# Two-layer decoder: attention, gated linear attention, spatial gating and gated FFNs

A Trainium2 kernel in raw Bass, and a series of changes to it. Each change is traced through the code, then its result is given.

The kernel holds the activations in SBUF as 128-partition tiles and runs one instruction stream per engine, ordered only by explicit semaphores. The sync engine loads weight tiles, GpSimd splits them into high and low halves, and the tensor engine projects into eight PSUM banks that `slot2(r)` hands out as four two-bank slots. A loop over `NBP` pairs computes gated linear attention in chunks of 64. A loop over head pairs then computes softmax attention, in which the Vector engine adds the score table and takes the extreme, the Activation engine exponentiates and copies transposed tiles into `a_pt`, and the tensor engine multiplies them with the values. Output projections, two feed-forward blocks and a spatial gating unit follow, with counted waits guarding each reuse of a bank or buffer.

## The inputs

The reference program's inputs, by name, type and shape:

~~~text
x: float32 [1, 1024, 1024]
positions: int32 [1, 1024]
norm_mix: float32 [2, 1024]
norm_ffn: float32 [2, 1024]
w_in_ab: float32 [1, 1024, 3088]
w_gate_up: float32 [1, 16, 256]
b_gate_up: float32 [1, 256]
g_out_b: float32 [1, 128]
w_out_ab: float32 [1, 1024, 1024]
w_in_c: float32 [1, 1024, 2048]
g_sgu: float32 [1, 1024]
w_spatial: float32 [1, 8, 128, 128]
b_spatial: float32 [1, 8, 128]
w_out_c: float32 [1, 1024, 1024]
w_up: float32 [2, 1024, 5632]
conv_w: float32 [2, 3, 5632]
conv_b: float32 [2, 5632]
w_down: float32 [2, 2816, 1024]
norm_final: float32 [1024]
~~~

## The kernel

This version passes the check below. Parts that the changes do not touch are left out, as marked.

~~~python
from contextlib import ExitStack
import numpy as np
import concourse.bass as bass
from concourse import mybir
F32 = mybir.dt.float32
F32R = mybir.dt.float32r
I32 = mybir.dt.int32
U32 = mybir.dt.uint32
ALU = mybir.AluOpType
ACT = mybir.ActivationFunctionType
P = 128
D = 1024
S = 1024
HALF = 512
KT = D // P
ST = S // P
NHP = 4
NBP = 2
CH = 64
NCH = S // CH
FT = 2816 // P
NBLK = FT // 2
ROT = 16
THETA = 500000.0
EPS = 1e-6
A_SCALE = 0.125
TAU = 16.0
NEG = -1e30
BRANCHES = ((128, 1), (512, 4), (2048, 16))
QA, KA, VA, QB, KB, VB, RB = 0, 4, 8, 12, 14, 16, 20
C_ID, C_U, C_TRIL, C_M64, C_INV, C_SGN, C_N = 0, 128, 256, 384, 512, 513, 514
G_MIX0, G_MIX1, G_FFN0, G_FFN1, G_FIN, G_SGU, G_OUT, G_N = 0, 8, 16, 24, 32, 40, 48, 49
TWO_PI = 2.0 * np.pi
PI_PARTS = []
# ... lines 35 to 41 left out
MAGIC = 12582912.0
# ... lines 43 to 62 left out
def build(nc, xT, pos, consts, logmul, gains, wgu, bgu, wgl, w_in, w_out, w_u, w_v, w_outc, wsT, bsp,
          w_up, w_dn, conv, outT):
    with ExitStack() as ctx:
        arena = -(-nc.sbuf_base // 64) * 64
        def sb(name, kb, shape, dt=F32):
            return nc.alloc_sbuf_tensor_at(name, shape, dt, offset=arena + int(kb * 1024))
        def sem(name):
            return ctx.enter_context(nc.semaphore(name))
        act_hi = sb("act_hi", 0, [P, KT, S], F32R)
        act_lo = sb("act_lo", 32, [P, KT, S], F32R)
        w_hi = sb("w_hi", 64, [P, 4, 1024], F32R)
        w_lo = sb("w_lo", 80, [P, 4, 1024], F32R)
        w_raw = sb("w_raw", 96, [P, 2, 1024])
        x = sb("x", 104, [P, KT, S])
        rstd = sb("rstd", 168, [P, S])
        sq = sb("sq", 172, [P, 2, S])
        acc = sb("acc", 180, [P, S])
        cst = sb("cst", 200, [P, C_N])
        gain = sb("gain", 202.25, [P, G_N])
        ones = sb("ones", 202.5, [P, P])
        cw = sb("cw", 203, [P, 2, 2 * FT, 4])
        tiny = sb("tiny", 204.5, [P, 64])
        carry = sb("carry", 204.75, [P, 4])
        g_hi = sb("g_hi", 136, [P, 4, S], F32R)
        g_lo = sb("g_lo", 152, [P, 4, S], F32R)
        fz = sb("fz", 184, [P, 2, S])
        fc = sb("fc", 192, [P, 2, S])
        oT = sb("oT", 136, [P, KT, S])
        vs = sb("vs", 136, [P, KT, ST, P])
        cz = sb("cz", 184, [P, 2, S])
        bspb = sb("bspb", 192, [P, KT * P])
        wst = sb("wst", 196, [P, KT, P])
        ropeC = sb("ropeC", 184, [P, S])
        ropeS = sb("ropeS", 188, [P, S])
        lmul = sb("lmul", 192, [P, S])
        glT = sb("glT", 196, [P, S])
# ... lines 99 to 123 left out
        ps = ctx.enter_context(nc.psum_tensor("ps", [P, 8, HALF], F32))
        def slot2(r):
            b = 2 * (r % 4)
            return ps[:, b:b + 2, :].rearrange("p b n -> p (b n)")
# ... lines 128 to 152 left out
        N_B = 0
        N_A = N_B + 6 * NBP
        N_WO = N_A + 3 * NHP
        N_F0 = N_WO + KT
        FFN_TILES = 3 * FT
        N_V = N_F0 + FFN_TILES
        N_CU = N_V + 8
        N_WOC = N_CU + KT
# ... lines 161 to 176 left out
        B = Bsem()
# ... lines 178 to 194 left out
        A = Asem()
        class Osem:
            def __init__(self, name):
                self.hi = sem(name + "_hi")
                self.lo = sem(name + "_lo")
                self.added = sem(name + "_added")
        WO, WOC = Osem("wo"), Osem("woc")
# ... lines 202 to 226 left out
        C = Csem()
# ... lines 228 to 230 left out
        R_A = 6 * NBP
        R_WO = R_A + 3 * NHP
        R_F0 = R_WO + KT
        FFN_RESULTS = 4 * NBLK + KT * NBLK
        R_V = R_F0 + FFN_RESULTS
        R_CU = R_V + 2 * ST
        R_WOC = R_CU + KT
# ... lines 238 to 240 left out
        def _(sp):
            def plain(n, src):
                if n >= 2:
                    sp.wait_ge(s_wsplit, n - 1)
                sp.dma_start(w_raw[:, n % 2, :], src).then_inc(s_wdma[n % 2], 16)
            def looped(base, per, i, t, src):
                sp.wait_ge(s_wsplit, i * per + (base + t - 1))
                sp.dma_start(w_raw[:, (base + t) % 2, :], src).then_inc(s_wdma[(base + t) % 2], 16)
            sp.dma_start(cst[:], consts).then_inc(s_cst, 16)
            sp.dma_start(gain[:], gains).then_inc(s_cst, 16)
            sp.dma_start(cw[:], conv).then_inc(s_cst, 16)
            for k in range(KT):
                sp.dma_start(x[:, k, :], xT[k]).then_inc(s_x[k], 16)
                if k == 1:
                    sp.dma_start(wgl_raw[:], wgl).then_inc(s_wglr, 16)
            sp.dma_start(pos_i[:], pos.partition_broadcast(P)).then_inc(s_tab, 16)
            sp.dma_start(lmul[:], logmul).then_inc(s_tab, 16)
            sp.dma_start(wgu_sb[0:16, :], wgu).then_inc(s_tab, 16)
            sp.dma_start(wgu_sb[16:17, :], bgu).then_inc(s_tab, 16)
            for bp in range(NBP):
                for t, blk in enumerate((KB + bp, QB + bp, VB + 2 * bp, VB + 2 * bp + 1, RB + 2 * bp, RB + 2 * bp + 1)):
                    plain(N_B + 6 * bp + t, w_in[blk])
            for hp in range(NHP):
                for t, blk in enumerate((VA + hp, KA + hp, QA + hp)):
                    plain(N_A + 3 * hp + t, w_in[blk])
            for m in range(KT):
                plain(N_WO + m, w_out[m])
            def ffn(base, layer):
                for t in range(4):
                    plain(base + t, w_up[layer, t])
                with sp.Fori(0, NBLK - 1) as i:
                    for t in range(4):
                        looped(base + 4, 6, i, t, w_up[layer, bass.ds(i * 4 + (4 + t), 1)].rearrange("a p n -> p (a n)"))
                    for t in range(2):
                        looped(base + 4, 6, i, 4 + t, w_dn[layer, bass.ds(i * 2 + t, 1)].rearrange("a p n -> p (a n)"))
                for t in range(2):
                    plain(base + FFN_TILES - 2 + t, w_dn[layer, FT - 2 + t])
            ffn(N_F0, 0)
            for t in range(8):
                plain(N_V + t, w_v[t])
                if t == 0:
                    sp.wait_ge(f0.glo, FT)
                    sp.dma_start(bspb[:], bsp.partition_broadcast(P)).then_inc(s_cmx, 16)
                    sp.dma_start(wst[:], wsT).then_inc(s_cmx, 16)
            for m in range(KT):
                plain(N_CU + m, w_u[m])
            for m in range(KT):
                plain(N_WOC + m, w_outc[m])
            ffn(N_F1, 1)
            for k in range(KT):
                sp.wait_ge(s_fin, k + 1)
                sp.dma_start(outT[k], x[:, k, :]).then_inc(s_out, 16)
            sp.wait_ge(s_out, 16 * KT)
        @block.gpsimd
        def _(pool):
            def split(parity, loaded, slot, done, *free):
                pool.wait_ge(s_wdma[parity], loaded)
                for s_free, count in free:
                    pool.wait_ge(s_free, count)
                pool.tensor_tensor(tiny[:, 62:63], w_raw[:, parity, 0:1], w_raw[:, parity, 0:1], ALU.mult)
                pool.tensor_scalar(w_hi[:, slot, :], w_raw[:, parity, :], 1.0, None, ALU.mult).then_inc(s_whi, 1)
                pool.wait_ge(s_whi, done)
                pool.tensor_tensor(w_lo[:, slot, :], w_raw[:, parity, :], w_hi[:, slot, :].bitcast(F32),
                                   ALU.subtract).then_inc(s_wsplit, 1)
            def plain(n, slot, *free):
                split(n % 2, 16 * (n // 2 + 1), slot, n + 2, *free)
            def looped(n0, i, per, slot, *free):
                split(n0 % 2, i * (8 * per) + 16 * (n0 // 2 + 1), slot, i * per + (n0 + 2), *free)
            pool.wait_ge(s_wglr, 16)
            pool.tensor_scalar(wgl_hi[:], wgl_raw[:], 1.0, None, ALU.mult).then_inc(s_whi, 1)
            pool.wait_ge(s_whi, 1)
            pool.tensor_tensor(wgl_lo[:], wgl_raw[:], wgl_hi[:].bitcast(F32), ALU.subtract).then_inc(s_wgl, 1)
            plain(0, 0)
            plain(1, 1)
            with pool.Fori(0, (N_F0 - 2) // 2) as i:
                for t in range(2):
                    looped(2 + t, i, 2, t, (s_proj, i * 2 + (t + 1)))
            def ffn(base, res):
                for t in range(4):
                    plain(base + t, t, (s_proj, res - 1 if t == 0 else res))
                with pool.Fori(0, NBLK - 1) as i:
                    for t in range(4):
                        looped(base + 4 + t, i, 6, t % 2, (s_proj, i * 12 + (res + t + (1 if t < 2 else 3))))
                    for t in range(2):
                        looped(base + 8 + t, i, 6, 2 + t, (s_proj, i * 12 + (res + 4)))
                for t in range(2):
                    plain(base + FFN_TILES - 2 + t, 2 + t, (s_proj, res + FFN_RESULTS - KT))
            ffn(N_F0, R_F0)
            for t in range(4):
                plain(N_V + t, t, (s_proj, R_V - KT if t < 2 else R_V))
            for t in range(4):
                plain(N_V + 4 + t, t, (C.slot, t + 1) if t < 3 else (s_proj, R_V + ST))
            for m in range(KT):
                plain(N_CU + m, m % 2, (C.slot, 4 + m) if m < 2 else (s_proj, R_CU + m - 1))
            plain(N_WOC, 0, (s_proj, R_WOC - 1))
            plain(N_WOC + 1, 1, (s_proj, R_WOC))
            with pool.Fori(0, (KT - 2) // 2) as i:
                for t in range(2):
                    looped(N_WOC + 2 + t, i, 2, t, (s_proj, i * 2 + (R_WOC + t + 1)))
            ffn(N_F1, R_F1)
        def kv_col(c):
            return (c % 2) * HALF + (c // 2) * 256
        def groups_before(u):
            return sum(1 if v % 8 < 4 else 2 for v in range(u))
        @block.tensor
        def _(pe):
# ... lines 347 to 359 left out
            def project(out, slot, split_done, lo_sem=None):
                pe.wait_ge(s_wsplit, split_done)
                for k in range(KT):
                    if lo_sem is not None:
                        pe.wait_ge(lo_sem, k + 1)
                    ins = cross(out, act_hi[:, k, :], act_lo[:, k, :], w_hi[:, slot, k * P:(k + 1) * P],
                                w_lo[:, slot, k * P:(k + 1) * P], k, k == 0, k == KT - 1)
                ins.then_inc(s_proj, 1)
            def sum_squares(norm, out):
                pe.wait_ge(norm.acc, KT)
                for h in range(2):
                    ins = pe.matmul(out[:, h * HALF:(h + 1) * HALF], ones[:], acc[:, h * HALF:(h + 1) * HALF],
                                    start=True, stop=True)
                ins.then_inc(norm.sum, 1)
            pe.wait_ge(s_wgl, 1)
            out = ps[0:16, 0:2, :].rearrange("p b n -> p (b n)")
            for k in range(KT):
                pe.wait_ge(norms[0].lo, k + 1)
                ins = cross(out, act_hi[:, k, :], act_lo[:, k, :], wgl_hi[:, k, :], wgl_lo[:, k, :], k, k == 0, k == KT - 1)
            ins.then_inc(B.gl, 1)
            pe.wait_ge(s_setup, 1)
            sum_squares(norms[0], slot2(1))
            with pe.Fori(0, NBP) as i:
                def need(r):
                    if r == 0:
                        pe.wait_ge(B.free, i * 15 + 1)
                    elif 4 <= r < 14:
                        pe.wait_ge(B.free, i * 15 + (r - 2))
                    elif 14 <= r < 18:
                        pe.wait_ge(B.state, i * 31 + min(8 * (r - 13) + 1, 31))
                    elif r >= 18:
                        pe.wait_ge(B.free, i * 15 + (r - 6))
                def proj(r, t):
                    need(r)
                    project(slot2(r), t % 2, i * 6 + (N_B + t + 1))
                pe.wait_ge(norms[0].var, 1)
                proj(0, 0)
                proj(1, 1)
                need(2)
                pe.wait_ge(B.free, 1)
                pe.wait_ge(s_tab, 16 * 4)
                for st in range(ST):
                    ins = pe.matmul(slot2(2)[:, st * P:(st + 1) * P], glT[0:17, st * P:(st + 1) * P],
                                    wgu_sb[0:17, bass.ts(i, P)], start=True, stop=True)
                ins.then_inc(B.ready, 1)
                proj(3, 2)
# ... lines 406 to 417 left out
                for h in range(2):
                    need(7 + h)
                    pe.wait_ge(B.free, i * 15 + (1 + (4 if h == 0 else 6)))
                    for st in range(ST):
                        ins = pe.transpose(slot2(7 + h)[:, st * P:(st + 1) * P], b_vt[:, h, st * P:(st + 1) * P], ident)
# ... lines 423 to 436 left out
                for h in range(2):
                    need(15 + h)
                    rows = slice(64 * h, 64 * h + 64)
                    for st in range(ST):
                        cols = slice(st * P, (st + 1) * P)
                        ins = pe.matmul(slot2(15 + h)[:, cols], b_k[rows, cols], b_q[rows, cols], start=True, stop=True)
                    ins.then_inc(B.ready, 1)
                pe.wait_ge(B.state, i * 31 + 31)
                for h in range(2):
                    need(17 + h)
                    pe.wait_ge(B.free, i * 15 + (13 + h))
                    rows = slice(64 * h, 64 * h + 64)
                    out = slot2(17 + h)
                    att = b_att if h == 0 else b_cum
                    for st in range(ST):
                        pe.matmul(out[:, st * P:(st + 1) * P], b_vn[:, st, h * P:(h + 1) * P], att[:, st * P:(st + 1) * P],
                                  start=True, stop=True, skip_group_check=True)
                        for n in (2 * st, 2 * st + 1):
                            ins = pe.matmul(out[:, n * CH:(n + 1) * CH], b_st[rows, n, :], b_qe[rows, n * CH:(n + 1) * CH],
                                            start=False, stop=True, skip_group_check=True)
                    ins.then_inc(B.ready, 1)
                for h in range(2):
                    need(19 + h)
                    pe.wait_ge(B.osq, i * 6 + 3 * h + 1)
                    for c in range(2):
                        ins = pe.matmul(slot2(19 + h)[:, c * HALF:(c + 1) * HALF], ones[:], b_v[:, c * HALF:(c + 1) * HALF],
                                        start=True, stop=True)
                    ins.then_inc(B.ready, 1)
                pe.wait_ge(B.o, i * 14 + 9)
            pe.wait_ge(B.free, 15 * NBP + 1)
            with pe.Fori(0, NHP // 2) as i:
                for e in range(2):
                    def at(per, c):
                        return i * (2 * per) + (per * e + c)
                    def proj(t, bank):
                        out = ps[:, bank:bank + 2, :].rearrange("p b n -> p (b n)")
                        project(out, (N_A + 3 * e + t) % 2, i * 6 + (N_A + 3 * e + t + 1))
                    proj(0, 0)
                    proj(1, 2)
                    pe.wait_ge(A.free, at(1, 1))
                    for st in range(ST):
                        ins = pe.transpose(slot2(2)[:, st * P:(st + 1) * P], a_vt[:, st * P:(st + 1) * P], ident)
                    ins.then_inc(A.ready, 1)
                    proj(2, 0)
                    def scores(u):
                        h, qt = u // 8, u % 8
                        rows = slice(64 * h, 64 * h + 64)
                        if u == 0:
                            pe.wait_ge(A.k, at(1, 1))
                            pe.wait_ge(A.q, at(1, 1))
                        if u == 1:
                            pe.wait_ge(A.vn, at(1, 1))
                        if u >= 2:
                            pe.wait_ge(A.max, at(16, u - 1))
                        out = slot2(1 + u % 2)
                        keys = (qt + 1) * P
                        for c in range(0, keys, HALF):
                            n = min(HALF, keys - c)
                            ins = pe.matmul(out[:, c:c + n], a_q[rows, qt * P:(qt + 1) * P], a_k[rows, c:c + n],
                                            start=True, stop=True)
                        ins.then_inc(A.s, 1)
                    scores(0)
                    scores(1)
                    for u in range(16):
                        h, qt = u // 8, u % 8
                        pe.wait_ge(A.p, at(16, u + 1))
                        for gi, g0 in enumerate(range(0, qt + 1, 4)):
                            g = groups_before(u) + gi
                            if g >= 2:
                                pe.wait_ge(A.ptf, at(24, g - 1))
                            for kt in range(g0, min(g0 + 4, qt + 1)):
                                ins = pe.transpose(ps[:, g % 2, (kt - g0) * P:(kt - g0 + 1) * P],
                                                   a_s[:, u % 2, kt * P:(kt + 1) * P], ident)
                            ins.then_inc(A.pt, 1)
                        if u + 2 < 16:
                            scores(u + 2)
                        pe.wait_ge(A.ptf, at(24, groups_before(u + 1)))
                        ob = u // 4
                        if u % 4 == 0 and ob >= 2:
                            pe.wait_ge(A.of, at(4, ob - 1))
                        for kt in range(qt + 1):
                            ins = pe.matmul(ps[64 * h:64 * h + 64, 6 + ob % 2, (qt % 4) * P:(qt % 4 + 1) * P],
                                            a_vn[:, kt, 64 * h:64 * h + 64], a_pt[:, u % 2, kt * P:(kt + 1) * P],
                                            start=(kt == 0), stop=(kt == qt))
                        ins.then_inc(A.pv, 1)
            def residual(O, base, before):
                before()
                for m in range(KT):
                    if m >= 4:
                        pe.wait_ge(O.added, m - 3)
                    project(slot2(m), (base + m) % 2, base + m + 1, O.lo if m == 0 else None)
            def before_wo():
                pe.wait_ge(A.of, 4 * NHP)
                pe.wait_ge(A.max, 16 * NHP)
                pe.wait_ge(A.ptf, 24 * NHP)
            residual(WO, N_WO, before_wo)
            def ffn(F, base, norm, prev):
                pe.wait_ge(prev.added, KT)
                def up(r, t, slot, split_done, lo_sem=None):
                    project(slot2(r), slot, split_done, lo_sem)
# ... lines 537 to 565 left out
            F_TOTAL = 4 + 12 * (NBLK - 1) + 8
# ... lines 567 to 599 left out
            def c_u(r, m):
                if r >= 4:
                    pe.wait_ge(C.free, r - 3)
                project(slot2(r), (N_CU + m) % 2, N_CU + m + 1)
# ... lines 604 to 609 left out
            for g in range(KT):
                r = 2 + g
                if r >= 4:
                    pe.wait_ge(C.free, r - 3)
                for n in range(ST):
                    ins = pe.matmul(slot2(r)[:, n * P:(n + 1) * P], vs[:, g, n, :], wst[:, g, :], start=True, stop=True)
                ins.then_inc(C.ready, 1)
            for m in range(2, KT):
                c_u(8 + m, m)
            residual(WOC, N_WOC, lambda: pe.wait_ge(C.free, 16))
            ffn(f1, N_F1, norms[3], WOC)
            pe.wait_ge(f1.free, F_TOTAL)
            sum_squares(norms[4], slot2(0))
        @block.vector
        def _(dve):
            def carry_wait(j):
                dve.memset(carry[:, j:j + 1], 0.0)
            def norm_rstd(norm, psum):
                dve.wait_ge(norm.sum, 1)
                v, t = sq[:, 0, :], sq[:, 1, :]
                dve.tensor_scalar(v, psum, 1.0 / D, EPS, ALU.mult, ALU.add).then_inc(norm.var, 1)
                dve.wait_ge(norm.exp, 1)
                dve.scalar_tensor_tensor(t, v, -0.5, rstd[:], ALU.mult, ALU.mult).then_inc(norm.var, 1)
                dve.wait_ge(norm.var, 2)
                dve.tensor_tensor(v, t, rstd[:], ALU.mult).then_inc(norm.var, 1)
                dve.wait_ge(norm.var, 3)
                dve.scalar_tensor_tensor(rstd[:], v, 1.5, rstd[:], ALU.add, ALU.mult).then_inc(norm.rstd, 1)
            def accumulate(norm, k):
                dve.wait_ge(norm.sq, k + 1)
                if k:
                    dve.wait_ge(norm.acc, k)
                if k == 0:
                    dve.tensor_copy(acc[:], sq[:, 0, :]).then_inc(norm.acc, 1)
                else:
                    dve.tensor_tensor(acc[:], acc[:], sq[:, k % 2, :], ALU.add).then_inc(norm.acc, 1)
            def act_low(norm, k):
                dve.wait_ge(norm.hi, k + 1)
                dve.scalar_tensor_tensor(act_lo[:, k, :], x[:, k, :], gain[:, norm.col + k:norm.col + k + 1],
                                         act_hi[:, k, :].bitcast(F32), ALU.mult, ALU.subtract).then_inc(norm.lo, 1)
# ... lines 649 to 660 left out
            def step(ins):
                ins.then_inc(s_rope_v, 1)
                n_v[0] += 1
                dve.wait_ge(s_rope_v, n_v[0])
# ... lines 665 to 673 left out
            step(dve.scalar_tensor_tensor(ropeC[:], r_r[:], -2.0, r_r[:], ALU.mult, ALU.mult))
            dve.scalar_tensor_tensor(ropeC[:], ropeC[:], 1.0, rstd[:], ALU.add, ALU.mult).then_inc(s_rope_v, 1)
            dve.scalar_tensor_tensor(ropeS[:], ropeS[:], cst[:, C_SGN:C_SGN + 1], rstd[:], ALU.mult,
                                     ALU.mult).then_inc(s_rope_v, 1)
            n_v[0] += 2
            rope_done = n_v[0]
            with dve.Fori(0, NBP) as i:
                weights = (0, 1, 3, 5, 9, 14)
                def ready(r):
                    if r in weights:
                        dve.wait_ge(s_proj, i * 6 + (weights.index(r) + 1))
                    else:
                        dve.wait_ge(B.ready, i * 15 + (r + 1 - sum(w < r for w in weights)))
                def chunks(t):
                    return t.rearrange("p (n c) -> p n c", c=CH)
                def at(t, c):
                    return chunks(t)[:, :, c:c + 1].to_broadcast([P, NCH, CH])
                ready(0)
# ... lines 692 to 705 left out
                dve.wait_ge(B.free, i * 15 + 6)
                dve.tensor_tensor(chunks(b_e[:]), at(b_cum[:], CH - 1), chunks(b_cum[:]), ALU.subtract).then_inc(B.dec, 1)
                dve.wait_ge(B.e, i * 6 + 3)
                dve.tensor_tensor(b_kd[:], b_k[:], b_e[:], ALU.mult).then_inc(B.dec, 1)
                ready(5)
                dve.tensor_tensor(b_vt[:, 1, :], slot2(5), rstd[:], ALU.mult).then_inc(B.free, 1)
                dve.wait_ge(B.dec, i * 6 + 2)
                dve.tensor_tensor(chunks(b_e[:]), chunks(b_cum[:]), at(b_cum[:], CH // 2 - 1), ALU.subtract).then_inc(B.dec, 1)
                dve.wait_ge(B.e, i * 6 + 6)
                dve.scalar_tensor_tensor(b_qe[:], b_q[:], A_SCALE, b_cum[:], ALU.mult, ALU.mult).then_inc(B.dec, 1)
# ... lines 716 to 724 left out
                dve.tensor_tensor(b_r[:, 0, :], slot2(9), rstd[:], ALU.mult).then_inc(B.free, 1)
                dve.memset(b_st[:, 0, :], 0.0).then_inc(B.state, 1)
                dve.memset(b_att[:], 0.0).then_inc(B.o, 1)
                for g in range(4):
                    ready(10 + g)
                    kv = slot2(10 + g)
                    for c in range(4):
                        n = 4 * g + c
                        if n == NCH - 1:
                            break
                        dve.wait_ge(B.state, i * 31 + (2 * n + 1))
                        for h in range(2):
                            rows = slice(64 * h, 64 * h + 64)
                            ins = dve.scalar_tensor_tensor(
                                b_st[rows, n + 1, :], b_st[rows, n, :], b_cum[rows, n * CH + CH - 1:(n + 1) * CH],
                                kv[rows, kv_col(c) + h * P:kv_col(c) + (h + 1) * P], ALU.mult, ALU.add)
                            ins.then_inc(B.state, 1)
                ready(14)
                dve.tensor_tensor(b_r[:, 1, :], slot2(14), rstd[:], ALU.mult).then_inc(B.free, 1)
                mask = cst[:, C_M64:C_M64 + P].bitcast(U32)
                dve.wait_ge(B.state, i * 31 + 31)
                dve.memset(b_cum[:], 0.0).then_inc(B.o, 1)
                dve.wait_ge(B.o, i * 14 + 2)
                for h in range(2):
                    ready(15 + h)
                    carry_wait(h)
                    att = b_att if h == 0 else b_cum
                    for c in range(ST):
                        ins = dve.copy_predicated(att[:, c * P:(c + 1) * P], mask, slot2(15 + h)[:, c * P:(c + 1) * P])
                    ins.then_inc(B.free, 1)
                for h in range(2):
                    ready(17 + h)
                    dve.tensor_copy(b_k[:] if h == 0 else b_q[:], slot2(17 + h)).then_inc(B.free, 1)
                for h in range(2):
                    o = b_k if h == 0 else b_q
                    v, y, t = b_e, b_kd, b_qe
                    c0 = i * 14 + (2 + 6 * h)
                    ready(19 + h)
                    dve.tensor_scalar(v[:], slot2(19 + h), 1.0 / P, EPS, ALU.mult, ALU.add).then_inc(B.o, 1)
                    dve.wait_ge(B.osq, i * 6 + (3 * h + 3))
                    dve.scalar_tensor_tensor(t[:], v[:], -0.5, y[:], ALU.mult, ALU.mult).then_inc(B.o, 1)
                    dve.wait_ge(B.o, c0 + 2)
                    dve.tensor_tensor(t[:], t[:], y[:], ALU.mult).then_inc(B.o, 1)
                    dve.wait_ge(B.o, c0 + 3)
                    dve.scalar_tensor_tensor(y[:], t[:], 1.5, y[:], ALU.add, ALU.mult).then_inc(B.o, 1)
                    dve.wait_ge(B.o, c0 + 4)
                    dve.scalar_tensor_tensor(t[:], o[:], gain[:, G_OUT:G_OUT + 1], y[:], ALU.mult, ALU.mult).then_inc(B.o, 1)
                    dve.wait_ge(B.o, c0 + 5)
                    dve.wait_ge(B.silu, i * 2 + (h + 1))
                    dve.tensor_tensor(oT[:, bass.ds(i * 2 + (4 + h), 1), :].rearrange("p a n -> p (a n)"), t[:],
                                      b_r[:, h, :], ALU.mult).then_inc(B.o, 1)
            dve.wait_ge(s_rope_v, rope_done)
            with dve.Fori(0, NHP // 2) as i:
                for e in range(2):
                    def at(per, c):
                        return i * (2 * per) + (per * e + c)
                    dve.wait_ge(s_proj, i * 6 + (R_A + 3 * e + 1))
                    dve.tensor_tensor(a_vt[:], slot2(0), rstd[:], ALU.mult).then_inc(A.free, 1)
                    def rope(psum, out, sh, n0, done):
                        carry_wait(0 if n0 == 0 else 1)
                        dve.stream_shuffle(sh[:], psum, [(j + 8) % 16 if j < 16 else j for j in range(32)]
                                           ).then_inc(A.rope, 1)
                        dve.tensor_tensor(out[:], psum, ropeC[:], ALU.mult).then_inc(A.rope, 1)
                        dve.wait_ge(A.rope, at(6, n0 + 1))
                        dve.tensor_tensor(sh[:], sh[:], ropeS[:], ALU.mult).then_inc(A.rope, 1)
                        dve.wait_ge(A.rope, at(6, n0 + 3))
                        dve.tensor_tensor(out[:], out[:], sh[:], ALU.add).then_inc(done, 1)
                    dve.wait_ge(s_proj, i * 6 + (R_A + 3 * e + 2))
                    rope(slot2(1), a_k, a_sh, 0, A.k)
                    dve.wait_ge(s_proj, i * 6 + (R_A + 3 * e + 3))
                    rope(slot2(0), a_q, a_t, 3, A.q)
                    def top(u):
                        keys = (u % 8 + 1) * P
                        dve.wait_ge(A.s, at(16, u + 1))
                        carry_wait(2 + u % 2)
                        dve.tensor_tensor_reduce(a_s[:, u % 2, 0:keys], slot2(1 + u % 2)[:, 0:keys],
                                                 lmul[:, S - keys:S], -A_SCALE, 1e30, ALU.add, ALU.min,
                                                 tiny[:, 8 + u % 2:9 + u % 2]).then_inc(A.max, 1)
                    def scale(u):
                        keys = (u % 8 + 1) * P
                        dve.wait_ge(A.e, at(16, u + 1))
                        dve.reciprocal(tiny[:, 16 + u % 2:17 + u % 2], tiny[:, 12 + u % 2:13 + u % 2]).then_inc(A.rl, 1)
                        dve.wait_ge(A.rl, at(16, u + 1))
                        dve.tensor_scalar(a_s[:, u % 2, 0:keys], a_s[:, u % 2, 0:keys],
                                          tiny[:, 16 + u % 2:17 + u % 2], None, ALU.mult).then_inc(A.p, 1)
                    top(0)
                    for u in range(16):
# ... lines 812 to 814 left out
            def residual(O, res, norm, reload):
                for k in range(KT):
                    dve.wait_ge(O.hi, k + 1)
                    src = oT if O is WO else vs
                    t = src[:, k, :] if O is WO else src[:, k, :, :].rearrange("p a b -> p (a b)")
                    dve.tensor_tensor(act_lo[:, k, :], t, act_hi[:, k, :].bitcast(F32), ALU.subtract).then_inc(O.lo, 1)
                if reload:
                    dve.wait_ge(s_xr, 16 * KT)
                for m in range(KT):
                    dve.wait_ge(s_proj, res + m + 1)
                    dve.tensor_tensor(x[:, m, :], x[:, m, :], slot2(m), ALU.add).then_inc(O.added, 1)
                    if m:
                        accumulate(norm, m - 1)
# ... lines 828 to 831 left out
            def ffn(F, layer, res, norm, nxt, last):
                def up(n, r_slot, g):
                    dve.wait_ge(s_proj, n)
                    dve.tensor_tensor(fz[:, g, :], slot2(r_slot), rstd[:], ALU.mult).then_inc(F.free, 1)
                def taps(g, cid, tap0, tile):
# ... lines 837 to 839 left out
                    dve.scalar_tensor_tensor(fc[:, g, 1:S], fz[:, g, 0:S - 1], c1, fc[:, g, 1:S],
                                             ALU.mult, ALU.add).then_inc(F.tap, 1)
                    dve.wait_ge(F.tap, tap0 + 1)
                    dve.scalar_tensor_tensor(fc[:, g, 2:S], fz[:, g, 0:S - 2], c0, fc[:, g, 2:S],
                                             ALU.mult, ALU.add).then_inc(F.tap, 1)
                def gate(tap, j, par, t):
                    dve.wait_ge(F.tap, tap)
# ... lines 847 to 858 left out
                with dve.Fori(0, (NBLK - 1) // 2) as i:
                    for par in range(2):
# ... lines 861 to 867 left out
                        for m in range(KT):
                            n = 4 + 12 * par + 4 + m
                            dve.wait_ge(s_proj, i * 24 + (res + n + 1))
                            dve.tensor_tensor(x[:, m, :], x[:, m, :], slot2(n + 1), ALU.add).then_inc(F.free, 1)
                base = 4 + 12 * (NBLK - 1)
                for m in range(KT):
                    dve.wait_ge(s_proj, res + base + m + 1)
                    dve.tensor_tensor(x[:, m, :], x[:, m, :], slot2(base + m + 1), ALU.add).then_inc(F.free, 1)
                    if m:
                        if not last:
# ... lines 878 to 884 left out
            dve.wait_ge(C.rn, 1)
            dve.tensor_copy(tiny[:, 20:28], ps[:, 7, 0:8]).then_inc(C.rnf, 1)
            dve.wait_ge(s_cmx, 16 * 2)
            dve.tensor_tensor(wst[:], wst[:], cst[:, None, C_TRIL:C_TRIL + P].to_broadcast([P, KT, P]), ALU.mult).then_inc(C.ws, 1)
            dve.wait_ge(C.vsq, 16)
            sums = tiny[:, 28:44]
            v8, y8, t8 = tiny[:, 44:52], tiny[:, 52:60], tiny[:, 0:8]
            dve.tensor_tensor(v8, sums[:, 0:8], sums[:, 8:16], ALU.add).then_inc(C.t, 1)
            dve.wait_ge(C.t, 1)
            dve.tensor_scalar(v8, v8, 1.0 / D, EPS, ALU.mult, ALU.add).then_inc(C.t, 1)
            dve.wait_ge(C.ta, 2)
            dve.scalar_tensor_tensor(t8, v8, -0.5, y8, ALU.mult, ALU.mult).then_inc(C.t, 1)
            dve.wait_ge(C.t, 3)
            dve.tensor_tensor(t8, t8, y8, ALU.mult).then_inc(C.t, 1)
            dve.wait_ge(C.t, 4)
            dve.scalar_tensor_tensor(y8, t8, 1.5, y8, ALU.add, ALU.mult).then_inc(C.t, 1)
            dve.wait_ge(C.t, 5)
            for st in range(ST):
                dve.tensor_scalar(vs[:, :, st, :], vs[:, :, st, :], y8[:, st:st + 1], None, ALU.mult).then_inc(C.vn, 1)
            def c_scale(r, m):
                dve.wait_ge(s_proj, R_CU + m + 1)
                if m >= 2:
                    dve.wait_ge(C.gated, m - 1)
                dve.tensor_tensor(cz[:, m % 2, :], slot2(r), rstd[:], ALU.mult).then_inc(C.free, 1)
            def c_gate(m):
                dve.wait_ge(C.u, m + 1)
                t = vs[:, m, :, :].rearrange("p a b -> p (a b)")
                dve.tensor_tensor(t, t, cz[:, m % 2, :], ALU.mult).then_inc(C.gated, 1)
            c_scale(0, 0)
            c_scale(1, 1)
            for g in range(KT):
                r = 2 + g
                dve.wait_ge(C.ready, g + 1)
                dve.scalar_tensor_tensor(vs[:, g, :, :], slot2(r).rearrange("p (a b) -> p a b", b=P),
                                         gain[:, G_SGU + g:G_SGU + g + 1],
                                         bspb[:, None, g * P:(g + 1) * P].to_broadcast([P, ST, P]),
                                         ALU.mult, ALU.add).then_inc(C.free, 1)
            dve.wait_ge(C.free, 10)
            c_gate(0)
# ... lines 924 to 935 left out
        def _(act):
            def guess(norm):
                act.wait_ge(norm.var, 1)
                act.activation(rstd[:], sq[:, 0, :], ACT.Ln).then_inc(norm.ln, 1)
                act.wait_ge(norm.ln, 1)
                act.activation(rstd[:], rstd[:], ACT.Exp, scale=-0.5).then_inc(norm.exp, 1)
            def high(norm, k):
                act.activation(act_hi[:, k, :], x[:, k, :], ACT.Copy, scale=gain[:, norm.col + k:norm.col + k + 1]
                               ).then_inc(norm.hi, 1)
            def square(norm, k):
                if k >= 2:
                    act.wait_ge(norm.acc, k - 1)
                act.activation(sq[:, k % 2, :], x[:, k, :], ACT.Square).then_inc(norm.sq, 1)
# ... lines 949 to 954 left out
            act.wait_ge(s_rope_v, 10)
            act.activation(ropeS[:], r_a[:], ACT.Sin).then_inc(s_rope_a, 1)
            act.activation(r_r[:], r_a[:], ACT.Sin, scale=0.5).then_inc(s_rope_a, 1)
            with act.Fori(0, NBP) as i:
# ... lines 959 to 972 left out
                for h in range(2):
                    act.wait_ge(B.free, i * 15 + (15 + h))
                    if h == 1:
                        act.wait_ge(B.ready, i * 15 + 14)
                    act.activation(b_v[:], (b_k if h == 0 else b_q)[:], ACT.Square).then_inc(B.osq, 1)
                    act.wait_ge(B.o, i * 14 + (2 + 6 * h + 1))
                    act.activation(b_kd[:], b_e[:], ACT.Ln).then_inc(B.osq, 1)
                    act.wait_ge(B.osq, i * 6 + (3 * h + 2))
                    act.activation(b_kd[:], b_kd[:], ACT.Exp, scale=-0.5).then_inc(B.osq, 1)
            with act.Fori(0, NHP // 2) as i:
                for e in range(2):
                    def at(per, c):
                        return i * (2 * per) + (per * e + c)
                    act.wait_ge(A.ready, at(1, 1))
                    act.activation(a_vn[:].rearrange("p a b -> p (a b)"), slot2(2), ACT.Copy).then_inc(A.vn, 1)
                    def exp(u):
                        keys = (u % 8 + 1) * P
                        act.wait_ge(A.max, at(16, u + 1))
                        act.activation(a_s[:, u % 2, 0:keys], a_s[:, u % 2, 0:keys], ACT.Exp, scale=-1.0,
                                       bias=tiny[:, 8 + u % 2:9 + u % 2], accum_out=tiny[:, 12 + u % 2:13 + u % 2]
                                       ).then_inc(A.e, 1)
                    def take(u):
                        qt = u % 8
                        for gi, g0 in enumerate(range(0, qt + 1, 4)):
                            g = groups_before(u) + gi
                            n = min(g0 + 4, qt + 1) - g0
                            act.wait_ge(A.pt, at(24, g + 1))
                            if u >= 2:
                                act.wait_ge(A.pv, at(16, u - 1))
                            act.activation(a_pt[:, u % 2, g0 * P:(g0 + n) * P], ps[:, g % 2, 0:n * P], ACT.Copy
                                           ).then_inc(A.ptf, 1)
                    def out(u):
                        h, ob = u // 8, u // 4
                        act.wait_ge(A.pv, at(16, u + 1))
                        rows = slice(64 * h, 64 * h + 64)
                        act.activation(oT[rows, bass.ds(i * 2 + e, 1), (ob % 2) * HALF:(ob % 2 + 1) * HALF
                                          ].rearrange("p a n -> p (a n)"), ps[rows, 6 + ob % 2, :], ACT.Copy
                                       ).then_inc(A.of, 1)
                    exp(0)
                    for u in range(16):
                        if u + 1 < 16:
                            exp(u + 1)
                        take(u)
                        if u % 4 == 0 and u:
                            out(u - 1)
                    out(15)
            act.wait_ge(A.of, 4 * NHP)
            for k in range(KT):
                act.dma_start(x[:, k, :], xT[k]).then_inc(s_xr, 16)
            def residual(O, norm, src):
# ... lines 1023 to 1031 left out
                for k in range(KT):
                    high(norm, k)
            act.wait_ge(B.o, 14 * NBP)
            residual(WO, norms[1], lambda k: oT[:, k, :])
            def ffn(F, layer, norm, nxt, last):
                def start(g, n, tile_w, tile_b, cu_free):
                    act.wait_ge(F.free, n)
                    if cu_free is not None:
                        act.wait_ge(F.glo, cu_free)
                    act.activation(fc[:, g, :], fz[:, g, :], ACT.Identity, scale=tile_w, bias=tile_b).then_inc(F.cid, 1)
                def silu(tap):
                    act.wait_ge(F.tap, tap)
                    act.activation(fz[:, 0, :], fc[:, 0, :], ACT.Silu).then_inc(F.silu, 1)
                def g_high(j, par, t):
                    act.wait_ge(F.gated, j)
                    act.activation(g_hi[:, 2 * par + t, :], fc[:, 1, :], ACT.Copy).then_inc(F.ghi, 1)
# ... lines 1048 to 1077 left out
            for n in range(16):
# ... lines 1079 to 1081 left out
                act.activation(vv, ps[:, n % 6, :].rearrange("p (a b) -> p a b", b=P), ACT.Gelu_apprx_tanh,
                               scale=tiny[:, 20 + st:21 + st]).then_inc(C.vf, 1)
                act.wait_ge(C.vf, n + 1)
                act.activation(sq[:, 0, 0:HALF].rearrange("p (a b) -> p a b", b=P), vv, ACT.Square,
                               accum_out=tiny[:, 28 + n:29 + n]).then_inc(C.vsq, 1)
            act.wait_ge(C.t, 2)
            act.activation(tiny[:, 52:60], tiny[:, 44:52], ACT.Ln).then_inc(C.ta, 1)
            act.wait_ge(C.ta, 1)
            act.activation(tiny[:, 52:60], tiny[:, 52:60], ACT.Exp, scale=-0.5).then_inc(C.ta, 1)
            for m in range(KT):
                act.wait_ge(C.free, m + 1 if m < 2 else 8 + m + 1)
                act.activation(cz[:, m % 2, :], cz[:, m % 2, :], ACT.Gelu_apprx_tanh).then_inc(C.u, 1)
            residual(WOC, norms[3], lambda k: vs[:, k, :, :].rearrange("p a b -> p (a b)"))
            ffn(f1, 1, norms[3], norms[4], True)
            guess(norms[4])
def kernel(x, positions, norm_mix, norm_ffn, w_in_ab, w_gate_up, b_gate_up, g_out_b, w_out_ab, w_in_c, g_sgu,
# ... lines 1098 to 1100 left out
    def tiles(w):
        n = w.shape[1] // P
        return np.ascontiguousarray(w.reshape(KT, P, n, P).transpose(2, 1, 0, 3)).reshape(n, P, KT * P)
    def cols(v):
        return v.reshape(-1, P).T
# ... lines 1106 to 1137 left out
    args = [nc.dram_tensor(n, a.shape, mybir.dt.from_np(a.dtype), kind="ExternalInput").ap() for n, a in arrays.items()]
    args.append(nc.dram_tensor("outT", (KT, P, S), F32, kind="ExternalOutput").ap())
# ... lines 1140 to 1144 left out
~~~

## The check

Each version is built for the chip and then run in the instruction-level simulator with its race detector on. The run must end, and the outputs must be finite and agree with the reference within bounds. A version can fail by a data race (a PSUM bank conflict among them), a semaphore race, a deadlock, NaN or inf, wrong values, a read of memory that it has not written, or a refusal by the build. The simulator fills memory that was never written with NaN and refuses most reads of bytes that still belong to an earlier tile.

## Change 1, to the kernel above

~~~diff
--- before.py
+++ after.py
@@ -997,8 +997,7 @@
                             g = groups_before(u) + gi
                             n = min(g0 + 4, qt + 1) - g0
                             act.wait_ge(A.pt, at(24, g + 1))
-                            if u >= 2:
-                                act.wait_ge(A.pv, at(16, u - 1))
+                            act.wait_ge(A.pv, at(16, max(u - 1, 0)))
                             act.activation(a_pt[:, u % 2, g0 * P:(g0 + n) * P], ps[:, g % 2, 0:n * P], ACT.Copy
                                            ).then_inc(A.ptf, 1)
                     def out(u):
~~~

The Activation engine's `take` now waits on `A.pv` for every `u`, with the count `at(16, max(u - 1, 0))`, where it had waited only from `u` of 2 on. Two things are to be checked: whether the tensor engine can reach each `A.pv` count without the copy that waits for it, and whether each half of `a_pt` is overwritten only after its last reading matmuls finish.

The tensor engine raises `A.pv` once per `u`, on the last matmul of that `u`, so 16 times in a head pair. `at(16, 0)` is `i * 32 + 16 * e`, which is 0, 16, 32 and 48 over the four pairs: the total of the pairs before. `take(u)` first waits for `A.pt`, and the transposes that raise it stand in the tensor engine's program behind all matmuls of earlier pairs. From `u` of 2 on the count `u - 1` is met by the matmuls of `u - 2`, which stand before the transposes of `u`. The tensor engine's `A.ptf` waits before the transposes of `u` ask only for copies of earlier `u`; it waits for the copies of `u` only before the matmuls of `u` itself. No awaited increment needs the copy that waits.

The copy writes `a_pt[:, u % 2, ...]`, which the matmuls of `u - 2` read last. `u - 1` increments cover indices 0 to `u - 2`, and matmuls complete in program order, so all readers have ended. For `u` of 0 and 1 the last readers are `u` of 14 and 15 in the pair before, and `at(16, 0)` includes both.

Verdict: it passes the check.

Result: the version passed the check.

## Change 2, on top of change 1

~~~diff
--- before.py
+++ after.py
@@ -82,7 +82,6 @@
         ones = sb("ones", 202.5, [P, P])
         cw = sb("cw", 203, [P, 2, 2 * FT, 4])
         tiny = sb("tiny", 204.5, [P, 64])
-        carry = sb("carry", 204.75, [P, 4])
         g_hi = sb("g_hi", 136, [P, 4, S], F32R)
         g_lo = sb("g_lo", 152, [P, 4, S], F32R)
         fz = sb("fz", 184, [P, 2, S])
@@ -383,6 +382,7 @@
                 def need(r):
                     if r == 0:
                         pe.wait_ge(B.free, i * 15 + 1)
+                        pe.wait_ge(B.o, i * 14)
                     elif 4 <= r < 14:
                         pe.wait_ge(B.free, i * 15 + (r - 2))
                     elif 14 <= r < 18:
@@ -450,7 +450,7 @@
                     att = b_att if h == 0 else b_cum
                     for st in range(ST):
                         pe.matmul(out[:, st * P:(st + 1) * P], b_vn[:, st, h * P:(h + 1) * P], att[:, st * P:(st + 1) * P],
-                                  start=True, stop=True, skip_group_check=True)
+                                  start=True, stop=False)
                         for n in (2 * st, 2 * st + 1):
                             ins = pe.matmul(out[:, n * CH:(n + 1) * CH], b_st[rows, n, :], b_qe[rows, n * CH:(n + 1) * CH],
                                             start=False, stop=True, skip_group_check=True)
@@ -462,8 +462,8 @@
                         ins = pe.matmul(slot2(19 + h)[:, c * HALF:(c + 1) * HALF], ones[:], b_v[:, c * HALF:(c + 1) * HALF],
                                         start=True, stop=True)
                     ins.then_inc(B.ready, 1)
-                pe.wait_ge(B.o, i * 14 + 9)
             pe.wait_ge(B.free, 15 * NBP + 1)
+            pe.wait_ge(B.o, 14 * NBP)
             with pe.Fori(0, NHP // 2) as i:
                 for e in range(2):
                     def at(per, c):
@@ -471,6 +471,8 @@
                     def proj(t, bank):
                         out = ps[:, bank:bank + 2, :].rearrange("p b n -> p (b n)")
                         project(out, (N_A + 3 * e + t) % 2, i * 6 + (N_A + 3 * e + t + 1))
+                    pe.wait_ge(A.max, at(16, 0))
+                    pe.wait_ge(A.ptf, at(24, 0))
                     proj(0, 0)
                     proj(1, 2)
                     pe.wait_ge(A.free, at(1, 1))
@@ -512,8 +514,8 @@
                             scores(u + 2)
                         pe.wait_ge(A.ptf, at(24, groups_before(u + 1)))
                         ob = u // 4
-                        if u % 4 == 0 and ob >= 2:
-                            pe.wait_ge(A.of, at(4, ob - 1))
+                        if u % 4 == 0:
+                            pe.wait_ge(A.of, at(4, max(ob - 1, 0)))
                         for kt in range(qt + 1):
                             ins = pe.matmul(ps[64 * h:64 * h + 64, 6 + ob % 2, (qt % 4) * P:(qt % 4 + 1) * P],
                                             a_vn[:, kt, 64 * h:64 * h + 64], a_pt[:, u % 2, kt * P:(kt + 1) * P],
@@ -622,8 +624,8 @@
             sum_squares(norms[4], slot2(0))
         @block.vector
         def _(dve):
-            def carry_wait(j):
-                dve.memset(carry[:, j:j + 1], 0.0)
+            def carry_wait():
+                dve.memset(tiny[:, 63:64], 0.0)
             def norm_rstd(norm, psum):
                 dve.wait_ge(norm.sum, 1)
                 v, t = sq[:, 0, :], sq[:, 1, :]
@@ -747,7 +749,7 @@
                 dve.wait_ge(B.o, i * 14 + 2)
                 for h in range(2):
                     ready(15 + h)
-                    carry_wait(h)
+                    carry_wait()
                     att = b_att if h == 0 else b_cum
                     for c in range(ST):
                         ins = dve.copy_predicated(att[:, c * P:(c + 1) * P], mask, slot2(15 + h)[:, c * P:(c + 1) * P])
@@ -780,23 +782,23 @@
                         return i * (2 * per) + (per * e + c)
                     dve.wait_ge(s_proj, i * 6 + (R_A + 3 * e + 1))
                     dve.tensor_tensor(a_vt[:], slot2(0), rstd[:], ALU.mult).then_inc(A.free, 1)
-                    def rope(psum, out, sh, n0, done):
-                        carry_wait(0 if n0 == 0 else 1)
-                        dve.stream_shuffle(sh[:], psum, [(j + 8) % 16 if j < 16 else j for j in range(32)]
+                    def rope(psum, out, n0, done):
+                        carry_wait()
+                        dve.stream_shuffle(a_sh[:], psum, [(j + 8) % 16 if j < 16 else j for j in range(32)]
                                            ).then_inc(A.rope, 1)
                         dve.tensor_tensor(out[:], psum, ropeC[:], ALU.mult).then_inc(A.rope, 1)
                         dve.wait_ge(A.rope, at(6, n0 + 1))
-                        dve.tensor_tensor(sh[:], sh[:], ropeS[:], ALU.mult).then_inc(A.rope, 1)
+                        dve.tensor_tensor(a_sh[:], a_sh[:], ropeS[:], ALU.mult).then_inc(A.rope, 1)
                         dve.wait_ge(A.rope, at(6, n0 + 3))
-                        dve.tensor_tensor(out[:], out[:], sh[:], ALU.add).then_inc(done, 1)
+                        dve.tensor_tensor(out[:], out[:], a_sh[:], ALU.add).then_inc(done, 1)
                     dve.wait_ge(s_proj, i * 6 + (R_A + 3 * e + 2))
-                    rope(slot2(1), a_k, a_sh, 0, A.k)
+                    rope(slot2(1), a_k, 0, A.k)
                     dve.wait_ge(s_proj, i * 6 + (R_A + 3 * e + 3))
-                    rope(slot2(0), a_q, a_t, 3, A.q)
+                    rope(slot2(0), a_q, 3, A.q)
                     def top(u):
                         keys = (u % 8 + 1) * P
                         dve.wait_ge(A.s, at(16, u + 1))
-                        carry_wait(2 + u % 2)
+                        carry_wait()
                         dve.tensor_tensor_reduce(a_s[:, u % 2, 0:keys], slot2(1 + u % 2)[:, 0:keys],
                                                  lmul[:, S - keys:S], -A_SCALE, 1e30, ALU.add, ALU.min,
                                                  tiny[:, 8 + u % 2:9 + u % 2]).then_inc(A.max, 1)
~~~

The change replaces `carry` with one `tiny` column, shares `a_sh` between both `rope` calls, alters the attention matmuls' group flags, and moves or adds tensor-engine waits. Two things are to be checked: whether successive Vector writes of `tiny[:, 63:64]` and `a_sh` are ordered after earlier accesses of those bytes, and whether each `start=True, stop=False` group is properly closed before its bank's next group.

`carry_wait()` issues `dve.memset(tiny[:, 63:64], 0.0)` with no increment. In the B loop it runs after `ready(15)` and again after `ready(16)`. The wait `dve.wait_ge(B.o, i * 14 + 2)` ahead of both covers work only up to the `memset` of `b_cum`. The first increment behind the first `tiny` write is `B.free` on the last `copy_predicated`, and the Vector engine does not wait for it before the second write. `ready(16)` waits for products into `slot2(16)`. Their `need(16)` asks `B.state` for `i * 31 + 25`, and the tensor engine's wait on `B.free` at `i * 15 + (13 + h)` comes after them.

So nothing orders the second write of the column after the first. Both store 0.0, so a chip would hold the same bytes; the detector's rule is what breaks. Sharing `a_sh` is a second fault, since the second `stream_shuffle` is not ordered after the first call's add, but the attention loop comes later.

The flags do no harm on the chip: two 64-column matmuls complete each 128-column group before the next `st` opens. The check ends in a data race on `tiny`.

Verdict: it fails with a data race.

Result: the version failed with a data race.

~~~text
RaceCondition: Single-core race (core 0)
WRITE(tiny_62) without proper synchronization with prior op WRITE(tiny_62) which is DVE instruction #88, but this WRITE is only synchronized with DVE instructions through #87.
Prior Instruction I-6434 : DVE Memset wait:S[b_result_ready]>=R[DVE_tmp_6431] out=[dt.float32@tiny_62_set+63:[[64, 128], [1, 1]]] mode=Const constant=0 
Current Instruction I-6446 : DVE Memset wait:S[b_result_ready]>=R[DVE_tmp_6443] out=[dt.float32@tiny_62_set+63:[[64, 128], [1, 1]]] mode=Const constant=0 
~~~

## Change 3, to the kernel above

~~~diff
--- before.py
+++ after.py
@@ -512,8 +512,8 @@
                             scores(u + 2)
                         pe.wait_ge(A.ptf, at(24, groups_before(u + 1)))
                         ob = u // 4
-                        if u % 4 == 0 and ob >= 2:
-                            pe.wait_ge(A.of, at(4, ob - 1))
+                        if u % 4 == 0:
+                            pe.wait_ge(A.of, at(4, max(ob - 1, 0)))
                         for kt in range(qt + 1):
                             ins = pe.matmul(ps[64 * h:64 * h + 64, 6 + ob % 2, (qt % 4) * P:(qt % 4 + 1) * P],
                                             a_vn[:, kt, 64 * h:64 * h + 64], a_pt[:, u % 2, kt * P:(kt + 1) * P],
~~~

The tensor engine now waits on `A.of` at every `u` divisible by 4, with the count `at(4, max(ob - 1, 0))`, where it had waited only for `ob` of 2 or more. Two things are to be checked: whether bank `6 + ob % 2` is copied out before its next matmul writes it, and whether the Activation engine's `out` can reach each count without the work that waits.

Bank `6 + ob % 2` is bank 6 for `ob` of 0 and 2, and bank 7 for 1 and 3. The copies are `out(3)`, `out(7)`, `out(11)` and `out(15)`, one per `ob`, each raising `A.of` once. `ob` of 2 waits for `at(4, 1)`, the copy of bank 6 by `out(3)`; `ob` of 3 waits for `at(4, 2)`, the copy of bank 7 by `out(7)`. For `ob` of 0 and 1 the count `at(4, 0)` is `i * 8 + 4 * e`, all copies of earlier pairs, which include `out(11)` of bank 6 and `out(15)` of bank 7. Each bank is read before its next matmul.

`out(15)` of the pair before waits for 16 `A.pv` increments, all from matmuls that the tensor engine issued before it entered the present pair. At `u` of 0 the line above already waits for `A.ptf` from `take(0)`, which stands behind that `out(15)` in the Activation queue. `out(3)` follows `exp(5)` and `take(4)`, `out(7)` follows `exp(9)` and `take(8)`. Their scores and transposes are issued before the tensor engine reaches `u` of 8 and 12, so no circle forms.

Verdict: it passes the check.

Result: the version passed the check.

## Change 4, on top of change 3

~~~diff
--- before.py
+++ after.py
@@ -383,6 +383,7 @@
                 def need(r):
                     if r == 0:
                         pe.wait_ge(B.free, i * 15 + 1)
+                        pe.wait_ge(B.o, i * 14)
                     elif 4 <= r < 14:
                         pe.wait_ge(B.free, i * 15 + (r - 2))
                     elif 14 <= r < 18:
@@ -462,8 +463,8 @@
                         ins = pe.matmul(slot2(19 + h)[:, c * HALF:(c + 1) * HALF], ones[:], b_v[:, c * HALF:(c + 1) * HALF],
                                         start=True, stop=True)
                     ins.then_inc(B.ready, 1)
-                pe.wait_ge(B.o, i * 14 + 9)
             pe.wait_ge(B.free, 15 * NBP + 1)
+            pe.wait_ge(B.o, 14 * NBP)
             with pe.Fori(0, NHP // 2) as i:
                 for e in range(2):
                     def at(per, c):
@@ -471,6 +472,8 @@
                     def proj(t, bank):
                         out = ps[:, bank:bank + 2, :].rearrange("p b n -> p (b n)")
                         project(out, (N_A + 3 * e + t) % 2, i * 6 + (N_A + 3 * e + t + 1))
+                    pe.wait_ge(A.max, at(16, 0))
+                    pe.wait_ge(A.ptf, at(24, 0))
                     proj(0, 0)
                     proj(1, 2)
                     pe.wait_ge(A.free, at(1, 1))
@@ -737,12 +740,11 @@
                             rows = slice(64 * h, 64 * h + 64)
                             ins = dve.scalar_tensor_tensor(
                                 b_st[rows, n + 1, :], b_st[rows, n, :], b_cum[rows, n * CH + CH - 1:(n + 1) * CH],
-                                kv[rows, kv_col(c) + h * P:kv_col(c) + (h + 1) * P], ALU.mult, ALU.add)
+                                kv[rows, c * 256 + h * P:c * 256 + (h + 1) * P], ALU.mult, ALU.add)
                             ins.then_inc(B.state, 1)
                 ready(14)
                 dve.tensor_tensor(b_r[:, 1, :], slot2(14), rstd[:], ALU.mult).then_inc(B.free, 1)
                 mask = cst[:, C_M64:C_M64 + P].bitcast(U32)
-                dve.wait_ge(B.state, i * 31 + 31)
                 dve.memset(b_cum[:], 0.0).then_inc(B.o, 1)
                 dve.wait_ge(B.o, i * 14 + 2)
                 for h in range(2):
@@ -997,8 +999,7 @@
                             g = groups_before(u) + gi
                             n = min(g0 + 4, qt + 1) - g0
                             act.wait_ge(A.pt, at(24, g + 1))
-                            if u >= 2:
-                                act.wait_ge(A.pv, at(16, u - 1))
+                            act.wait_ge(A.pv, at(16, max(u - 1, 0)))
                             act.activation(a_pt[:, u % 2, g0 * P:(g0 + n) * P], ps[:, g % 2, 0:n * P], ACT.Copy
                                            ).then_inc(A.ptf, 1)
                     def out(u):
~~~

The change moves and adds waits on `B.o`, `A.max`, `A.ptf` and `A.pv`, reads `kv` at `c * 256` in place of `kv_col(c)`, and drops a `B.state` wait. Two things are to be checked: whether `c * 256` addresses the columns holding chunk `c`'s product, and whether the state steps reading `b_cum` are ordered before the `memset` of `b_cum`.

`kv_col(c)` gives 0, 512, 256 and 768 for `c` of 0 to 3, while `c * 256` gives 0, 256, 512 and 768. The diff leaves the products where they were in the version it starts from, whose read at `kv_col(c)` found chunk `c`. For `c` of 1 and 2 each state step therefore adds the other chunk's product. That is a fault of values, seen only when outputs are compared after the run; the second place is met during it.

A state step reads `b_cum[rows, n * CH + CH - 1:(n + 1) * CH]` after waiting for `B.state` at `i * 31 + (2 * n + 1)`. The `memset` of `b_st` gives 1 and each `n` gives 2, so `n` of 14 waits for 29, which covers `n` of 13, and itself raises 30 and 31. The next wait, `ready(14)`, is on a projection whose `need(14)` asks `B.state` for only `i * 31 + 9`.

`dve.memset(b_cum[:], 0.0)` then overwrites column 959, which both steps of 14 read, and no wait covers those reads. Queue order is not a semaphore wait, so this write is a data race.

Verdict: it fails with a data race.

Result: the version failed with a data race.

~~~text
RaceCondition: Single-core race (core 0)
WRITE(b_cum_79) without proper synchronization with prior op READ(b_cum_79) which is DVE instruction #84, but this WRITE is only synchronized with DVE instructions through #83.
Prior Instruction I-6419 : DVE TensorScalarPtr wait:S[b_state]>=R[DVE_tmp_6416] out=[dt.float32@b_st_88_set+1920:[[2048, 64], [1, 128]]] in=[dt.float32@b_st_88_set+1792:[[2048, 64], [1, 128]], dt.float32@b_cum_79_set+959:[[1024, 64], [1, 1]], dt.float32@ps_set+1536:[[4096, 64], [1, 128]]] op0=AluOpType.mult reverse0=False op1=AluOpType.add reverse1=False apply_transpose=False is_tensor_scalar_addr=False is_scalar_tensor_tensor=True is_tensor_tensor_scan=False negate_second_output=False  update:S[b_state]++1
[cut]
~~~

## Change 5, on top of change 3

~~~diff
--- before.py
+++ after.py
@@ -383,6 +383,7 @@
                 def need(r):
                     if r == 0:
                         pe.wait_ge(B.free, i * 15 + 1)
+                        pe.wait_ge(B.o, i * 14)
                     elif 4 <= r < 14:
                         pe.wait_ge(B.free, i * 15 + (r - 2))
                     elif 14 <= r < 18:
@@ -462,8 +463,8 @@
                         ins = pe.matmul(slot2(19 + h)[:, c * HALF:(c + 1) * HALF], ones[:], b_v[:, c * HALF:(c + 1) * HALF],
                                         start=True, stop=True)
                     ins.then_inc(B.ready, 1)
-                pe.wait_ge(B.o, i * 14 + 9)
             pe.wait_ge(B.free, 15 * NBP + 1)
+            pe.wait_ge(B.o, 14 * NBP)
             with pe.Fori(0, NHP // 2) as i:
                 for e in range(2):
                     def at(per, c):
@@ -997,8 +998,7 @@
                             g = groups_before(u) + gi
                             n = min(g0 + 4, qt + 1) - g0
                             act.wait_ge(A.pt, at(24, g + 1))
-                            if u >= 2:
-                                act.wait_ge(A.pv, at(16, u - 1))
+                            act.wait_ge(A.pv, at(16, max(u - 1, 0)))
                             act.activation(a_pt[:, u % 2, g0 * P:(g0 + n) * P], ps[:, g % 2, 0:n * P], ACT.Copy
                                            ).then_inc(A.ptf, 1)
                     def out(u):
~~~

The tensor engine's `B.o` wait moves from the loop's end to `need(0)` and after the loop, with full-iteration counts, and `take` waits on `A.pv` for every `u`. Two things are to be checked: whether `slot2(20)` is read before banks 0 and 1 are written again, and whether every `A.pv` count in `take` is reachable and covers the earlier reads of `a_pt`.

`slot2(20)` is banks 0 and 1, and its reader is `dve.tensor_scalar(v[:], slot2(19 + h), ...)` at `h` of 1. In one iteration `B.o` counts two `memset` lines, six steps for `h` of 0, then that read as the ninth, and the product into `oT` as the fourteenth. The next writer is `proj(0, 0)`, behind `need(0)` in the loop and behind the `14 * NBP` wait after it. Iteration 1 waits for 14 and the attention loop for 28, so both include the ninth increment. The last steps need `slot2(20)`, `B.osq` and `B.silu`, which concern slots 9, 14 and 17 to 20 of the same iteration, all issued before the wait.

In `take`, `u` of 2 or more waits for `u - 1` increments of `A.pv`, through the matmuls of `u - 2`, the last readers of that half of `a_pt`. For `u` of 0 and 1, `at(16, 0)` is all 16 per earlier pair, which covers `u` of 14 and 15. These matmuls stand before the transposes whose `A.pt` the copy has already awaited, so every count is reachable.

Verdict: it passes the check.

Result: the version passed the check.

## Change 6, on top of change 3

~~~diff
--- before.py
+++ after.py
@@ -383,6 +383,7 @@
                 def need(r):
                     if r == 0:
                         pe.wait_ge(B.free, i * 15 + 1)
+                        pe.wait_ge(B.o, i * 14)
                     elif 4 <= r < 14:
                         pe.wait_ge(B.free, i * 15 + (r - 2))
                     elif 14 <= r < 18:
@@ -462,8 +463,8 @@
                         ins = pe.matmul(slot2(19 + h)[:, c * HALF:(c + 1) * HALF], ones[:], b_v[:, c * HALF:(c + 1) * HALF],
                                         start=True, stop=True)
                     ins.then_inc(B.ready, 1)
-                pe.wait_ge(B.o, i * 14 + 9)
             pe.wait_ge(B.free, 15 * NBP + 1)
+            pe.wait_ge(B.o, 14 * NBP)
             with pe.Fori(0, NHP // 2) as i:
                 for e in range(2):
                     def at(per, c):
@@ -471,6 +472,8 @@
                     def proj(t, bank):
                         out = ps[:, bank:bank + 2, :].rearrange("p b n -> p (b n)")
                         project(out, (N_A + 3 * e + t) % 2, i * 6 + (N_A + 3 * e + t + 1))
+                    pe.wait_ge(A.max, at(16, 0))
+                    pe.wait_ge(A.ptf, at(24, 0))
                     proj(0, 0)
                     proj(1, 2)
                     pe.wait_ge(A.free, at(1, 1))
~~~

The tensor engine's `B.o` wait moves to `need(0)` and after the loop, with full-iteration counts, and each head pair opens with waits on `A.max` and `A.ptf`. Two things are to be checked: whether the Vector engine's read of `slot2(20)` ends before banks 0 and 1 are rewritten, and whether the `A.max` and `A.ptf` counts are reachable when the tensor engine waits for them.

The Vector engine raises `B.o` 14 times per iteration: two `memset` lines, then six steps for each `h`. The read of `slot2(20)`, banks 0 and 1, is the first step of `h` of 1, the ninth. `need(0)` precedes `proj(0, 0)`, the next write of those banks, and asks for 0 in iteration 0 and 14 in iteration 1. After the loop `14 * NBP` asks for 28 before the attention's `proj(0, 0)`. Each count includes the ninth of the iteration just ended, so the read is over. The remaining steps depend on `ready(20)`, `B.osq` and `B.silu` of that iteration, whose matmuls precede the wait.

For the head pairs, `at(16, 0)` and `at(24, 0)` are 0 in the first pair and afterwards 16 and 24 for each earlier pair. A pair gives 24 `A.ptf`, eight `u` with one group and eight with two. At `u` of 15 the tensor engine has already waited for `at(24, 24)`, the same number. It has also waited for 16 `A.p`; these need 16 `A.e`, and `exp(15)` needs 16 `A.max`. Both counts are met when the wait is reached.

Verdict: it passes the check.

Result: the version passed the check.

## Change 7, on top of change 5

~~~diff
--- before.py
+++ after.py
@@ -463,8 +463,8 @@
                         ins = pe.matmul(slot2(19 + h)[:, c * HALF:(c + 1) * HALF], ones[:], b_v[:, c * HALF:(c + 1) * HALF],
                                         start=True, stop=True)
                     ins.then_inc(B.ready, 1)
+                pe.wait_ge(B.o, i * 14 + 9)
             pe.wait_ge(B.free, 15 * NBP + 1)
-            pe.wait_ge(B.o, 14 * NBP)
             with pe.Fori(0, NHP // 2) as i:
                 for e in range(2):
                     def at(per, c):
@@ -472,6 +472,8 @@
                     def proj(t, bank):
                         out = ps[:, bank:bank + 2, :].rearrange("p b n -> p (b n)")
                         project(out, (N_A + 3 * e + t) % 2, i * 6 + (N_A + 3 * e + t + 1))
+                    pe.wait_ge(A.max, at(16, 0))
+                    pe.wait_ge(A.ptf, at(24, 0))
                     proj(0, 0)
                     proj(1, 2)
                     pe.wait_ge(A.free, at(1, 1))
~~~

The `B.o` wait after the loop gives way to one for `i * 14 + 9` at each iteration's end, and each head pair opens with waits on `A.max` and `A.ptf`. Two things are to be checked: whether the ninth `B.o` increment covers the last read of `slot2(20)` before banks 0 and 1 are rewritten, and whether the `A.max` and `A.ptf` counts are reachable where they are awaited.

Within an iteration `B.o` is raised by the `memset` lines of `b_att` and `b_cum`, then by six steps for `h` of 0, which makes 8. The ninth sits on `dve.tensor_scalar(v[:], slot2(19 + h), ...)` at `h` of 1, the read of `slot2(20)` in banks 0 and 1. The tensor engine now ends iteration 0 on a count of 9 and iteration 1 on 23, which is 14 plus 9. So banks 0 and 1 have been read before the attention's `proj(0, 0)` writes them. `need(0)` still asks for 14 in iteration 1. Increments 10 to 14 work on `t`, `y`, `o` and `oT` in SBUF, so PSUM needs none of them after the loop. The ninth needs `ready(20)`, raised just before the wait.

The counts `at(16, 0)` and `at(24, 0)` name only earlier pairs, 0 for the first. In the pair before, the tensor engine at `u` of 15 waited for `A.ptf` at `at(24, 24)`, which equals the new count. It also waited for 16 `A.p`, which follow 16 `A.e`, the last of them behind 16 `A.max`. Both waits find their counts reached.

Verdict: it passes the check.

Result: the version passed the check.

## Change 8, on top of change 1

~~~diff
--- before.py
+++ after.py
@@ -383,6 +383,7 @@
                 def need(r):
                     if r == 0:
                         pe.wait_ge(B.free, i * 15 + 1)
+                        pe.wait_ge(B.o, i * 14)
                     elif 4 <= r < 14:
                         pe.wait_ge(B.free, i * 15 + (r - 2))
                     elif 14 <= r < 18:
@@ -462,8 +463,8 @@
                         ins = pe.matmul(slot2(19 + h)[:, c * HALF:(c + 1) * HALF], ones[:], b_v[:, c * HALF:(c + 1) * HALF],
                                         start=True, stop=True)
                     ins.then_inc(B.ready, 1)
-                pe.wait_ge(B.o, i * 14 + 9)
             pe.wait_ge(B.free, 15 * NBP + 1)
+            pe.wait_ge(B.o, 14 * NBP)
             with pe.Fori(0, NHP // 2) as i:
                 for e in range(2):
                     def at(per, c):
@@ -471,6 +472,8 @@
                     def proj(t, bank):
                         out = ps[:, bank:bank + 2, :].rearrange("p b n -> p (b n)")
                         project(out, (N_A + 3 * e + t) % 2, i * 6 + (N_A + 3 * e + t + 1))
+                    pe.wait_ge(A.max, at(16, 0))
+                    pe.wait_ge(A.ptf, at(24, 0))
                     proj(0, 0)
                     proj(1, 2)
                     pe.wait_ge(A.free, at(1, 1))
~~~

The tensor engine's `B.o` wait moves from the loop's end to `need(0)` and after the loop, and each head pair opens with waits on `A.max` and `A.ptf`. Two things are to be checked: whether the `B.o` counts are reachable and protect `slot2(20)` until it is read, and whether the `A.max` and `A.ptf` counts are met by work that does not need the projections behind them.

Each iteration of the Vector engine's B loop raises `B.o` 14 times, and the ninth is the read of `slot2(20)` by `tensor_scalar` at `h` of 1. That slot is banks 0 and 1, which `proj(0, 0)` writes next. Before it `need(0)` waits for `i * 14`: 0, then 14. After the loop the wait is for 28, ahead of the attention's first projection. Both 14 and 28 lie past the ninth of the iteration just ended, so the read is finished. Increments 10 to 14 need `B.osq` and `B.silu`, fed by slots 9, 14 and 17 to 20 of that same iteration, which the tensor engine issued before it waits.

The four pairs wait for `A.max` at 0, 16, 32 and 48 and for `A.ptf` at 0, 24, 48 and 72. A pair raises 16 and 24, so each count is the total of the pairs already issued, and the projections behind the waits supply none of it. The tensor engine itself waited for `at(24, 24)` at the `u` of 15 before, and for 16 `A.p`, which cannot exist without `exp(15)` and its 16 `A.max`.

Verdict: it passes the check.

Result: the version passed the check.
